# A change to a kernel

A Trainium2 kernel in Tile. Each change is traced through the code before it is run; then its result is given, and at the end why.

## The inputs

From the reference program:

~~~python
D_MODEL = 1024
BATCH = 1
SEQ = 1024
DEPTH = 1
N_META = 16
GDN_HEADS = D_MODEL // 256
GDN_DK = 128
GDN_DV = 128
FOX_HEADS = D_MODEL // 128
FOX_DH = 64
D_MIX = GDN_HEADS * GDN_DV + FOX_HEADS * FOX_DH
CONV_K = 4
CHUNK = 64
BLOCK_Q = 128
D_FF = -(-8 * D_MODEL // (3 * 256)) * 256
EPS = 1e-6
MASK_VALUE = -1e30
GDN_QKV = 2 * GDN_HEADS * GDN_DK + GDN_HEADS * GDN_DV
IN_SIZES = (GDN_HEADS * GDN_DK, GDN_HEADS * GDN_DK, GDN_HEADS * GDN_DV, GDN_HEADS * GDN_DV,
            GDN_HEADS, GDN_HEADS,
            FOX_HEADS * FOX_DH, FOX_HEADS * FOX_DH, FOX_HEADS * FOX_DH, FOX_HEADS)
D_IN = sum(IN_SIZES)
IN_SPLITS = tuple(int(s) for s in np.cumsum(IN_SIZES)[:-1])
kernel_name = "hymba_gdn_fox_hybrid_layer"
_drawn_inputs = setup_inputs
def setup_inputs(seed: int = 0) -> dict:
    key = jax.random.key(seed)
    ks = jax.random.split(key, 15)
    nrm = jax.random.normal
    dt = jnp.exp(jax.random.uniform(ks[6], (DEPTH, GDN_HEADS), minval=math.log(1e-3), maxval=math.log(1e-1)))
    return {
        "x": nrm(ks[0], (BATCH, SEQ, D_MODEL), jnp.float32),
        "meta_tokens": nrm(ks[1], (N_META, D_MODEL), jnp.float32),
        "attn_norm_w": 1.0 + 0.02 * nrm(ks[2], (DEPTH, D_MODEL), jnp.float32),
        "w_in": nrm(ks[3], (DEPTH, D_MODEL, D_IN), jnp.float32) * D_MODEL ** -0.5,
        "conv_w": nrm(ks[4], (DEPTH, CONV_K, GDN_QKV), jnp.float32) * CONV_K ** -0.5,
        "a_log": jnp.log(jax.random.uniform(ks[5], (DEPTH, GDN_HEADS), minval=1.0, maxval=16.0)),
        "dt_bias": dt + jnp.log(-jnp.expm1(-dt)),
        "gdn_norm_w": 1.0 + 0.02 * nrm(ks[7], (DEPTH, GDN_DV), jnp.float32),
        "fgate_b": 2.0 + 0.5 * nrm(ks[8], (DEPTH, FOX_HEADS), jnp.float32),
        "w_out": nrm(ks[9], (DEPTH, D_MIX, D_MODEL), jnp.float32) * D_MIX ** -0.5,
        "ffn_norm_w": 1.0 + 0.02 * nrm(ks[10], (DEPTH, D_MODEL), jnp.float32),
        "w_gate": nrm(ks[11], (DEPTH, D_MODEL, D_FF), jnp.float32) * D_MODEL ** -0.5,
        "w_up": nrm(ks[12], (DEPTH, D_MODEL, D_FF), jnp.float32) * D_MODEL ** -0.5,
        "w_down": nrm(ks[13], (DEPTH, D_FF, D_MODEL), jnp.float32) * D_FF ** -0.5,
        "final_norm_w": 1.0 + 0.02 * nrm(ks[14], (D_MODEL,), jnp.float32),
    }
def setup_inputs(seed=0):
    import zlib
    import numpy as np
    out = dict(_drawn_inputs(seed))
    spreads = {}
    factors = {'attn_norm_w': 3.374, 'gdn_norm_w': 6.799, 'ffn_norm_w': 11.542, 'final_norm_w': 8.258}
    for name, (base, spread) in spreads.items():
        noise = np.random.default_rng([zlib.crc32(name.encode()), seed]).standard_normal(out[name].shape)
        drawn = base * np.exp(spread * noise) if base else spread * noise
        out[name] = __import__('jax').numpy.asarray(drawn.astype(out[name].dtype))
    for name, factor in factors.items():
        out[name] = (out[name] * factor).astype(out[name].dtype)
    return out
~~~

## The kernel

This version passes the check below. Parts that the changes do not touch are left out, as marked.

~~~python
import math
from contextlib import ExitStack
import concourse.bass as bass
import concourse.tile as tile
from concourse import mybir
from concourse._compat import with_exitstack
from concourse.masks import make_identity
F32 = mybir.dt.float32
F32R = mybir.dt.float32r
AF = mybir.ActivationFunctionType
ALU = mybir.AluOpType
AX = mybir.AxisListType
P = 128
D = 1024
KT = D // P
NM = 16
S = 1024
T = NM + S
NT = S // P
GH = 4
FH = 8
DH = 64
DFF = 2816
NFF = DFF // P
EPS = 1e-6
WMAX = 2112
GQ, GK, GV, GZ, FQ, FK, FV = 0, 512, 1024, 1536, 2056, 2568, 3080
TCH = ((0, 348), (348, 346), (694, 346))
GRP = 4
MMB = 3
@with_exitstack
def tile_hymba_layer(ctx, tc, x, meta, attn_norm_w, w_in, conv_w, a_log, dt_bias, gdn_norm_w,
                     fgate_b, w_out, ffn_norm_w, w_gate, w_up, w_down, final_norm_w, out,
                     dbg=None, stop=99):
    nc = tc.nc
    x, out, w_in, conv_w = x[0], out[0], w_in[0], conv_w[0]
    w_out, w_gate, w_up, w_down = w_out[0], w_gate[0], w_up[0], w_down[0]
    w_in_v = w_in.rearrange("(k p) n -> p k n", p=P)
    def dump(name, ap):
        if dbg and name in dbg:
            nc.sync.dma_start(dbg[name], ap)
    const = ctx.enter_context(tc.tile_pool(name="const", bufs=1))
    dram = ctx.enter_context(tc.tile_pool(name="dram", bufs=1, space=bass.MemoryType.DRAM))
    ps = ctx.enter_context(tc.tile_pool(name="ps", bufs=1, space=bass.MemoryType.PSUM))
    def bank(tag, bufs, name):
        return ps.tile([P, 512], F32, tag=tag, bufs=bufs, name=name)
    def ps_mm(name):
        return bank("mm", MMB, name)
    def ps_s(name):
        return bank("sp", 2, name)
    def ps_t(name):
        return bank("tp", 5 - MMB, name)
    def ps_v(name):
        return bank("pv", 1, name)
    ident = const.tile([P, P], F32, name="ident")
    make_identity(nc, ident)
    ones = const.tile([P, P], F32, name="ones")
    nc.gpsimd.memset(ones, 1.0)
    triu = const.tile([P, P], F32, name="triu")
# ... lines 60 to 62 left out
    mhalf = const.tile([P, 32], F32, name="mhalf")
    nc.gpsimd.memset(mhalf, -0.5)
    gc_d = dram.tile([GH, S], F32, name="gc_d")
    rk_d = dram.tile([GH, T], F32, name="rk_d")
    rec_d = dram.tile([NT, P, 8, GH, P], F32, name="rec_d")
    ad_d = dram.tile([4, GH, NT, 32, 32], F32, name="ad_d")
    td_d = dram.tile([4, GH, NT, 32, 32], F32, name="td_d")
    ud_d = dram.tile([4, GH, NT, 32, 32], F32, name="ud_d")
    am_d = dram.tile([GH, NM, NM], F32, name="am_d")
    um_d = dram.tile([GH, NM, NM], F32, name="um_d")
    q_d = dram.tile([4, 2, P, S], F32, name="q_d")
    k_d = dram.tile([4, P, 2, T], F32, name="k_d")
    v_d = dram.tile([FH, T, P], F32, name="v_d")
    c_d = dram.tile([FH, T], F32, name="c_d")
    o_d = dram.tile([12, P, S], F32, name="o_d")
    ri_d = dram.tile([FH, S], F32, name="ri_d")
    wraw = ctx.enter_context(tc.tile_pool(name="wraw", bufs=2))
    wsp = ctx.enter_context(tc.tile_pool(name="wsp", bufs=2))
    def split(dst_hi, dst_lo, src):
        nc.scalar.copy(dst_hi, src)
        nc.vector.tensor_sub(dst_lo, src, dst_hi.bitcast(F32))
    def load_w(parts, name):
        n = sum(m for _, m in parts)
        raw = wraw.tile([P, WMAX], F32, tag="raw", name=f"raw_{name}")
        o = 0
        for src, m in parts:
            d = raw[:, o:o + m]
            if len(src.shape) == 3:
                d = d.rearrange("p (k c) -> p k c", k=src.shape[1])
            nc.sync.dma_start(d, src)
            o += m
        hi = wsp.tile([P, WMAX], F32R, tag="whi", name=f"whi_{name}")
        lo = wsp.tile([P, WMAX], F32R, tag="wlo", name=f"wlo_{name}")
        split(hi[:, :n], lo[:, :n], raw[:, :n])
        return hi, lo
    def win_block(c0, n, name):
        hi, lo = load_w([(w_in_v[:, :, c0:c0 + n], KT * n)], name)
        v = lambda t: t[:, :KT * n].rearrange("p (k c) -> p k c", k=KT)
        return v(hi), v(lo)
    def mm3(dst, pairs):
        n = len(pairs)
        for i, (lh, ll, rh, rl) in enumerate(pairs):
            nc.tensor.matmul(dst, lh, rh, start=(i == 0), stop=False)
            nc.tensor.matmul(dst, lh, rl, start=False, stop=False)
            nc.tensor.matmul(dst, ll, rh, start=False, stop=(i == n - 1))
    def inv_rms(dst, ssq, n, scale, tmp):
        nc.vector.tensor_scalar(tmp, ssq, scale, EPS, op0=ALU.mult, op1=ALU.add)
        nc.gpsimd.tensor_tensor(dst, tmp, mhalf[:tmp.shape[0], :n], op=ALU.pow)
    def bcast(ap, shape):
        return ap.to_broadcast(shape) if hasattr(ap, "to_broadcast") else ap.broadcast_to(shape)
    uctx = ExitStack()
    upool = uctx.enter_context(tc.tile_pool(name="upool", bufs=1, side="right"))
    uh = upool.tile([P, KT, T], F32R, name="uh")
    ul = upool.tile([P, KT, T], F32R, name="ul")
    gpool = ctx.enter_context(tc.tile_pool(name="gpool", bufs=1))
    pre = ExitStack()
    xp = pre.enter_context(tc.tile_pool(name="xp", bufs=3))
    xc = pre.enter_context(tc.tile_pool(name="xc", bufs=1))
    nwb = xc.tile([P, D], F32, name="nwb")
    nc.sync.dma_start(nwb, attn_norm_w[0].partition_broadcast(P))
    def norm_to(src, rows, wb, hi, lo, col, pool, nm):
        junk = pool.tile([P, D], F32, tag="junk", name=f"jk_{nm}")
        st = pool.tile([P, 4], F32, tag="st", name=f"st_{nm}")
        nc.scalar.activation(junk[:rows], src[:rows], AF.Square, accum_out=st[:rows, 0:1])
        inv_rms(st[:rows, 2:3], st[:rows, 0:1], 1, 1.0 / D, st[:rows, 1:2])
        xn = pool.tile([P, D], F32, tag="xn", name=f"xn_{nm}")
        nc.vector.scalar_tensor_tensor(xn[:rows], src[:rows], st[:rows, 2:3], wb[:rows],
                                       op0=ALU.mult, op1=ALU.mult)
        for g in range(2):
            pt = ps_t(f"pt_{nm}_{g}")
            pv = pt.rearrange("p (a b) -> p a b", a=4)[:, :, :rows]
            for i in range(4):
                k = 4 * g + i
                nc.tensor.transpose(pv[:, i, :], xn[:rows, P * k:P * k + P], ident[:rows, :rows])
            split_dst = (hi[:, 4 * g:4 * g + 4, col:col + rows], lo[:, 4 * g:4 * g + 4, col:col + rows])
            split(split_dst[0], split_dst[1], pv)
    def tok_cols(t):
        return (0, NM) if t < 0 else (NM + P * t, P)
    def proj_tm(t, w, c0, n, name, tag=ps_mm):
        col, rows = tok_cols(t)
        acc = tag(name)
        mm3(acc[:rows, :n], [(uh[:, k, col:col + rows], ul[:, k, col:col + rows],
                              w[0][:, k, c0:c0 + n], w[1][:, k, c0:c0 + n]) for k in range(KT)])
        return acc
    def proj_fm(w, m0, c0, n, name):
        acc = ps_mm(name)
        mm3(acc[:, :n], [(w[0][:, k, m0:m0 + P], w[1][:, k, m0:m0 + P],
                          uh[:, k, c0:c0 + n], ul[:, k, c0:c0 + n]) for k in range(KT)])
        return acc
    gt = gpool.tile([P, NT + 1, 8], F32, name="gt")
    fr = gpool.tile([P, NT + 1, FH], F32, name="fr")
    nc.gpsimd.memset(gt[:, NT], 0.0)
    nc.gpsimd.memset(fr[:, NT], 0.0)
    zp = pre.enter_context(tc.tile_pool(name="zp", bufs=3))
    def load_norm(t):
        rows = NM if t < 0 else P
        xt = xp.tile([P, D], F32, tag="xt", name=f"xt_{t}")
        src = meta if t < 0 else x[P * t:P * t + P]
        nc.sync.dma_start(xt[:rows], src)
        norm_to(xt, rows, nwb, uh, ul, 0 if t < 0 else NM + P * t, xp, f"a{t}")
    w = None
    for t in range(NT):
# ... lines 165 to 167 left out
        acc = proj_tm(t, w, 0, 264, f"z1_{t}")
        nc.vector.tensor_copy(gt[:, t], acc[:, 256:264])
        zt = zp.tile([P, 256], F32, tag="zt", name=f"zt1_{t}")
        nc.scalar.activation(zt, acc[:, :256], AF.Silu)
        nc.sync.dma_start(rec_d[t, :, 7, 2:4], zt.rearrange("p (h c) -> p h c", h=2))
    load_norm(-1)
    dump("uh", uh.bitcast(F32))
    dump("ul", ul.bitcast(F32))
    acc = proj_tm(-1, w, 256, 8, "zg")
    nc.vector.tensor_copy(gt[:NM, NT], acc[:NM, :8])
    pre.close()
    def softplus(y, n, nm):
        sh = [P, NT + 1, n]
        a = gpool.tile(sh, F32, name=f"spa_{nm}")
        b = gpool.tile(sh, F32, name=f"spb_{nm}")
        u = gpool.tile(sh, F32, name=f"spu_{nm}")
        l = gpool.tile(sh, F32, name=f"spl_{nm}")
        V = nc.vector
        V.scalar_tensor_tensor(a, y, -1.0, y, op0=ALU.mult, op1=ALU.min)
        nc.scalar.activation(a, a, AF.Exp)
        V.tensor_scalar(u, a, 1.0, None, op0=ALU.add)
# ... lines 189 to 193 left out
        V.tensor_scalar(a, y, 0.0, None, op0=ALU.max)
        V.tensor_add(l, l, a)
        return l
    NS = NT + 1
    gsm = gpool.tile([P, 16], F32, name="gsm")
# ... lines 199 to 201 left out
    nea = gpool.tile([P, GH], F32, name="nea")
    euler = gpool.tile([P, GH], F32, name="euler")
# ... lines 204 to 206 left out
    beta = gpool.tile([P, NS, GH], F32, name="beta")
    nbeta = gpool.tile([P, NS, GH], F32, name="nbeta")
# ... lines 209 to 212 left out
    ya = gpool.tile([P, NS, GH], F32, name="ya")
# ... lines 214 to 216 left out
    gcs = gpool.tile([P, NS, GH], F32, name="gcs")
    gla = gpool.tile([P, NS, GH], F32, name="gla")
# ... lines 219 to 227 left out
    egc = gpool.tile([P, NS, GH], F32, name="egc")
    kdec = gpool.tile([P, NS, GH], F32, name="kdec")
    egl = gpool.tile([P, NS, GH], F32, name="egl")
    negc_ = gpool.tile([P, NS, GH], F32, name="negegc")
# ... lines 232 to 236 left out
    gch = gpool.tile([P, GH, NT], F32, name="gch")
# ... lines 238 to 240 left out
    gct = gpool.tile([32, P], F32, name="gct")
# ... lines 242 to 244 left out
    gcmt = gpool.tile([GH, NM], F32, name="gcmt")
    nc.vector.tensor_copy(gcmt, pg2[:GH, P:P + NM])
    gcm_d = dram.tile([GH, NM], F32, name="gcm_d")
    nc.sync.dma_start(gcm_d, gcmt)
    gcmr = gpool.tile([NM, GH, NM], F32, name="gcmr")
# ... lines 250 to 256 left out
    fp = uctx.enter_context(tc.tile_pool(name="fp", bufs=2, side="right"))
    gpc = ExitStack()
    gp = gpc.enter_context(tc.tile_pool(name="gp", bufs=1))
    cwr = gp.tile([48, P], F32, name="cwr")
# ... lines 261 to 263 left out
    cw = gpool.tile([P, 4, 12], F32, name="cw")
    nc.vector.tensor_copy(cw, pcw[:, :48].rearrange("p (i m) -> p i m", i=4))
    mkv_d = dram.tile([GH, NM, 2, P], F32, name="mkv_d")
    nam = gpool.tile([NM, GH, NM], F32, name="nam")
    rq = gpool.tile([P, GH, NT], F32, name="rq")
    rk = gpool.tile([P, GH, NS], F32, name="rk")
    recv = rec_d.rearrange("t p o h c -> p o h t c")
    def conv_silu(w, m0, m, dst, nm):
        xt = gp.tile([P, 3 + T], F32, tag="cx", bufs=2, name=f"cx_{nm}")
        nc.gpsimd.memset(xt[:, 0:3], 0.0)
        for c0, n in TCH:
            acc = proj_fm(w, m0, c0, n, f"pj_{nm}_{c0}")
            nc.scalar.copy(xt[:, 3 + c0:3 + c0 + n], acc[:, :n])
        y = gp.tile([P, T], F32, tag="cy", name=f"cy_{nm}")
        nc.vector.tensor_scalar(y, xt[:, 0:T], cw[:, 0, m:m + 1], None, op0=ALU.mult)
        for i in range(1, 4):
            nc.vector.scalar_tensor_tensor(y, xt[:, i:i + T], cw[:, i, m:m + 1], y,
                                           op0=ALU.mult, op1=ALU.add)
        nc.scalar.activation(dst, y, AF.Silu)
    def tr8(src, nm):
        pts = []
        for g in range(2):
            pt = ps_t(f"tr_{nm}_{g}")
            for i in range(4):
                c = NM + P * (4 * g + i)
                nc.tensor.transpose(pt[:, P * i:P * i + P], src[:, c:c + P], ident)
            pts.append(pt)
        return pts
    def v3(ap, n=NT):
        return ap.rearrange("p (t c) -> p t c", t=n)
    def gdn_pre(h, kq, vt):
        stat = gp.tile([P, 2 * NS], F32, tag="kst", bufs=2, name=f"kst_{h}")
        nc.gpsimd.memset(stat, 1.0)
        ktok = gp.tile([P, NT, P], F32, tag="ktok", name=f"ktok_{h}")
        sq = gp.tile([P, S], F32, tag="sq", name=f"sq_{h}")
# ... lines 299 to 305 left out
        mkv = gp.tile([NM, 2, P], F32, tag="mkv", name=f"mkv_{h}")
        nc.scalar.copy(mkv, pt[:NM, 0:2 * P].rearrange("p (a c) -> p a c", a=2))
        junk = gp.tile([NM, P], F32, tag="junkm", name=f"junkm_{h}")
        nc.scalar.activation(junk, mkv[:, 0], AF.Square, accum_out=stat[:NM, NT:NT + 1])
        sq = gp.tile([P, S], F32, tag="sq", name=f"sqq_{h}")
# ... lines 311 to 319 left out
        rkt = gp.tile([NT, P + NM], F32, tag="rkt", name=f"rkt_{h}")
# ... lines 321 to 324 left out
        rkr = gp.tile([P, T], F32, tag="rkr", name=f"rkr_{h}")
        nc.sync.dma_start(rkr, rk_d[h].partition_broadcast(P))
        nc.vector.tensor_mul(kq[:, 0], kq[:, 0], rkr)
        gcr = gp.tile([P, NT, P], F32, tag="gcr", name=f"gcr_{h}")
        nc.sync.dma_start(gcr, gc_d[h].partition_broadcast(P).rearrange("p (t c) -> p t c", c=P))
        e = gp.tile([P, NT, P], F32, tag="e", name=f"e_{h}")
# ... lines 331 to 334 left out
        na = gp.tile([P, NT, P], F32, tag="na", name=f"na_{h}")
# ... lines 336 to 351 left out
        kf = gp.tile([P, NT], F32, tag="kf", name=f"kf_{h}")
        nc.vector.tensor_mul(kf, rk[:, h, 0:NT], kdec[:, 0:NT, h])
        nc.gpsimd.tensor_tensor(ktok, ktok, kf[:, :, None].broadcast_to([P, NT, P]), op=ALU.mult)
        vtok = gp.tile([P, NT, P], F32, tag="sq", name=f"vtok_{h}")
# ... lines 356 to 369 left out
        em = gp.tile([NM, NM], F32, tag="em", name=f"em_{h}")
# ... lines 371 to 380 left out
    for hp in range(2):
        c = 2 * P * hp
        kqs = [gp.tile([P, 2, T], F32, tag="kq", bufs=3, name=f"kq_{2 * hp + i}") for i in range(2)]
        vts = [gp.tile([P, T], F32, tag="vt", bufs=2, name=f"vt_{2 * hp + i}") for i in range(2)]
# ... lines 385 to 395 left out
    nc.sync.dma_start(am_d.rearrange("h i j -> i h j"), nam)
    dump("rec", rec_d)
    dump("nam", nam)
    dump("rq", rq)
    gpc.close()
    if stop <= 2:
        uctx.close()
        return
    spf = ExitStack()
    sf = spf.enter_context(tc.tile_pool(name="sf", bufs=1))
    V = nc.vector
    def invert(a, n, npart, nm):
        u = sf.tile([npart, n, n], F32, name=f"inv_{nm}")
        pr = sf.tile([npart, n, n], F32, name=f"invp_{nm}")
        nc.gpsimd.memset(u, 0.0)
        nc.gpsimd.memset(u.rearrange("p j k -> p (j k)")[:, 0:n * n:n + 1], 1.0)
        for i in range(1, n):
            V.tensor_tensor(pr[:, 0:i, 0:i], u[:, 0:i, 0:i],
                            a[:, i:i + 1, 0:i].broadcast_to([npart, i, i]), op=ALU.mult)
            V.tensor_reduce(u[:, 0:i, i], pr[:, 0:i, 0:i], AX.X, ALU.add)
        return u
    am = sf.tile([GH, NM, NM], F32, name="am")
    nc.sync.dma_start(am, am_d)
    um = invert(am, NM, GH, "m")
    nc.sync.dma_start(um_d, um)
    ad = sf.tile([P, 32, 32], F32, name="ad")
    nc.sync.dma_start(ad, ad_d.rearrange("b h t i j -> (b h t) i j"))
    u32 = invert(ad, 32, P, "r")
    t32 = sf.tile([P, 32, 32], F32, name="t32")
    V.tensor_copy(t32, u32.rearrange("p j k -> p k j"))
    nc.sync.dma_start(ud_d.rearrange("b h t j k -> (b h t) j k"), u32)
    nc.sync.dma_start(td_d.rearrange("b h t j k -> (b h t) j k"), t32)
    spf.close()
    lvc = ExitStack()
    lp = lvc.enter_context(tc.tile_pool(name="lp", bufs=1))
    tb = lp.tile([P, GH, NT, 32], F32, name="tb")
    ubk = lp.tile([P, GH, NT, 32], F32, name="ubk")
    for b in range(4):
        r = slice(32 * b, 32 * b + 32)
        nc.sync.dma_start(ubk[r], ud_d[b].rearrange("h t j k -> j h t k"))
        if b % 2 == 0:
            nc.sync.dma_start(tb[r], td_d[b].rearrange("h t j k -> j h t k"))
    def b3(col):
        return col[:, :, None].broadcast_to([col.shape[0], GH, P])
    LB = 4
    def levels(t0):
        na = lp.tile([P, LB, GH, P], F32, tag="na", bufs=2, name=f"na_{t0}")
        nc.sync.dma_start(na, rec_d[t0:t0 + LB, :, 0].rearrange("t p h c -> p t h c"))
        u = lp.tile([P, LB, GH, P], F32, tag="u", bufs=2, name=f"u_{t0}")
        nc.gpsimd.memset(u, 0.0)
        for b in range(4):
            r = slice(32 * b, 32 * b + 32)
            eng = nc.scalar.copy if b % 2 else V.tensor_copy
            eng(u[r, :, :, r], ubk[r, :, t0:t0 + LB].rearrange("p h t k -> p t h k"))
        y = lp.tile([P, LB, GH, 32], F32, tag="y", bufs=2, name=f"y_{t0}")
        rq = [(slice(32 * b, 32 * b + 32), slice(32 * b + 32, 32 * b + 64), b) for b in (0, 2)]
        v4 = lambda ap: ap.rearrange("p (i h c) -> p i h c", i=LB, h=GH)
        py = v4(ps_s(f"py_{t0}"))
# ... lines 454 to 459 left out
        py = v4(ps_s(f"pu_{t0}"))
# ... lines 461 to 466 left out
        lo, hi = slice(0, 64), slice(64, 128)
        for i in range(LB):
# ... lines 469 to 474 left out
            t2 = lp.tile([64, 2, GH, 64], F32, tag="t2", bufs=2, name=f"t2_{t0}_{i}")
# ... lines 476 to 481 left out
            ub = lp.tile([P, GH, P], F32, tag="ub", bufs=2, name=f"ub_{t0}_{i}")
# ... lines 483 to 487 left out
    scc = ExitStack()
    sp = scc.enter_context(tc.tile_pool(name="sp", bufs=1))
    st = {}
    mtc = ExitStack()
    mp = mtc.enter_context(tc.tile_pool(name="mp", bufs=1))
    mkv = mp.tile([NM, GH, 2, P], F32, name="mkv")
    nc.sync.dma_start(mkv, mkv_d.rearrange("h s a c -> s h a c"))
    umt = mp.tile([NM, GH, NM], F32, name="umt")
    nc.sync.dma_start(umt, um_d.rearrange("h j k -> j h k"))
    def fox_proj(base, dst, chunks, off, scale, nm):
        for b in range(2):
            w = win_block(base + 256 * b, 256, f"{nm}{b}")
            for i in range(2):
                m = 2 * b + i
                for c0, n in chunks:
                    acc = proj_fm(w, P * i, c0, n, f"pj_{nm}{m}_{c0}")
                    hl = fp.tile([P, 2, 512], F32R, tag="fhl", name=f"fhl_{nm}{m}_{c0}")
                    nc.scalar.activation(hl[:, 0, :n], acc[:, :n], AF.Copy, scale=scale)
                    nc.vector.scalar_tensor_tensor(hl[:, 1, :n], acc[:, :n], scale, hl[:, 0, :n].bitcast(F32),
                                                   op0=ALU.mult, op1=ALU.subtract)
                    nc.sync.dma_start(dst(m)[:, :, c0 - off:c0 - off + n], hl[:, :, :n].bitcast(F32))
    w = win_block(GZ, 256, "z0")
    for t in range(NT):
        acc = proj_tm(t, w, 0, 256, f"z0_{t}")
        zt = fp.tile([P, 256], F32, tag="fvt", name=f"zt0_{t}")
        nc.scalar.activation(zt, acc[:, :256], AF.Silu)
        nc.sync.dma_start(rec_d[t, :, 7, 0:2], zt.rearrange("p (h c) -> p h c", h=2))
    for b in (1, 0):
        n = 256 + 8 * b
        w = win_block(FV + 256 * b, n, f"fv{b}")
        for t in range(-1, NT):
            col, rows = tok_cols(t)
            acc = proj_tm(t, w, 0, n, f"fv{b}_{t}")
            vt = fp.tile([P, 4, 2, DH], F32R, tag="fvt", name=f"fvt{b}_{t}")
            av = acc[:rows, :256].rearrange("p (h d) -> p h d", d=DH)
            split(vt[:rows, :, 0], vt[:rows, :, 1], av)
            nc.sync.dma_start(v_d[4 * b:4 * b + 4, col:col + rows].rearrange("h t d -> t h d"),
                              vt[:rows].rearrange("p h a d -> p h (a d)").bitcast(F32))
            if b:
                nc.vector.tensor_copy(fr[:rows, NT if t < 0 else t], acc[:rows, 256:264])
    yf = gpool.tile([P, NS, FH], F32, name="yf")
    nc.vector.scalar_tensor_tensor(yf, fr, -1.0, gsm[:, None, 8:16].broadcast_to([P, NS, FH]),
                                   op0=ALU.mult, op1=ALU.subtract)
    lf = softplus(yf, FH, "f")
    cs = gpool.tile([P, NS, FH], F32, name="cs")
    pc = ps_t("pc")
# ... lines 534 to 537 left out
    car = gpool.tile([P, NT + 1, FH], F32, name="car")
    nc.vector.tensor_copy(car[:, 0], pc[:, 128:136])
    for t in range(NT):
        nc.vector.tensor_add(car[:, t + 1], car[:, t], pc[:, 64 + 8 * t:72 + 8 * t])
    nc.vector.tensor_add(cs[:, 0:NT], car[:, 0:NT], pc[:, 0:64].rearrange("p (t h) -> p t h", h=FH))
    nc.vector.tensor_copy(cs[:NM, NT], pc[:NM, 136:144])
    ccol = gpool.tile([P, FH, NT], F32, name="ccol")
    nc.vector.tensor_copy(ccol, cs[:, 0:NT].rearrange("p t h -> p h t"))
    pc2 = ps_t("pc2")
    nc.tensor.transpose(pc2[:64, :P], ccol.rearrange("p h t -> p (h t)"), ident)
    nc.tensor.transpose(pc2[:FH, P:P + NM], cs[:NM, NT, :], ident[:NM, :NM])
    crow = gpool.tile([64, P + NM], F32, name="crow")
    nc.vector.tensor_copy(crow[:, :P], pc2[:64, :P])
    nc.vector.tensor_copy(crow[:FH, P:], pc2[:FH, P:P + NM])
    nc.sync.dma_start(c_d[:, NM:T].rearrange("h (t c) -> h t c", c=P), crow[:, :P])
    nc.sync.dma_start(c_d[:, 0:NM], crow[:FH, P:])
    fox_proj(FK, lambda m: k_d[m], TCH, 0, 1.0, "fk")
    fox_proj(FQ, lambda m: q_d[m].rearrange("a p c -> p a c"), ((NM, 512), (NM + 512, 512)), NM, -DH ** -0.5, "fq")
    uctx.close()
    dump("v", v_d)
    if stop <= 3:
        return
    def meta_state():
        ub = mp.tile([NM, GH, NM], F32, name="ubm")
# ... lines 562 to 565 left out
        vn = mp.tile([NM, GH, P], F32, name="vnm")
        nc.scalar.copy(vn, pv[:NM].rearrange("p (h c) -> p h c", h=GH))
        pd = ps_s("pdm")
        for h in range(GH):
            nc.tensor.matmul(pd[:, P * h:P * h + P], mkv[:, h, 0], vn[:, h], start=True, stop=True)
        s0 = sp.tile([P, GH, P], F32, tag="state", bufs=2, name="s_m")
        nc.scalar.copy(s0, pd.rearrange("p (h c) -> p h c", h=GH))
        st["s"] = s0
    meta_state()
    mtc.close()
    gnw = sp.tile([P, P], F32, name="gnw")
    nc.sync.dma_start(gnw, gdn_norm_w[0].partition_broadcast(P))
    def chunk(t):
        h3 = lambda ap: ap.rearrange("p (h c) -> p h c", h=GH)
        ra = sp.tile([P, 2, GH, P], F32, tag="ra", bufs=2, name=f"ra_{t}")
        nc.sync.dma_start(ra, rec_d[t, :, 1:3])
        rb = sp.tile([P, 2, GH, P], F32, tag="rb", bufs=2, name=f"rb_{t}")
        nc.sync.dma_start(rb, rec_d[t, :, 3:5])
        rc = sp.tile([P, 2, GH, P], F32, tag="rc", bufs=2, name=f"rc_{t}")
        nc.sync.dma_start(rc, rec_d[t, :, 5:7])
        zt = sp.tile([P, GH, P], F32, tag="zt", bufs=2, name=f"zt_{t}")
# ... lines 587 to 589 left out
        s = st["s"]
        p1 = ps_mm(f"p1_{t}")
        for h in range(GH):
            nc.tensor.matmul(p1[:, P * h:P * h + P], kt[:, h], s[:, h], start=True, stop=True)
        r = sp.tile([P, GH, P], F32, tag="r", bufs=1, name=f"r_{t}")
        for h in range(GH):
            V.scalar_tensor_tensor(r[:, h], p1[:, P * h:P * h + P], negc_[:, t, h:h + 1], vtk[:, h],
                                   op0=ALU.mult, op1=ALU.add)
        p2n = ps_mm(f"pvn_{t}")
        for h in range(GH):
            nc.tensor.matmul(p2n[:, P * h:P * h + P], ub[:, h], r[:, h], start=True, stop=True)
        vn = sp.tile([P, GH, P], F32, tag="vn", bufs=2, name=f"vn_{t}")
        nc.scalar.copy(vn, h3(p2n))
        if t < NT - 1:
            sg = sp.tile([P, GH, P], F32, tag="sg", bufs=1, name=f"sg_{t}")
            nc.gpsimd.tensor_tensor(sg, s, b3(egl[:, t]), op=ALU.mult)
            pd = ps_mm(f"pd_{t}")
            for h in range(GH):
                nc.tensor.matmul(pd[:, P * h:P * h + P], ktd[:, h], vn[:, h], start=True, stop=True)
            s1 = sp.tile([P, GH, P], F32, tag="state", bufs=2, name=f"s_{t}")
            V.tensor_add(s1, h3(pd), sg)
            st["s"] = s1
        po = ps_mm(f"po_{t}")
        for h in range(GH):
            nc.tensor.matmul(po[:, P * h:P * h + P], qt[:, h], s[:, h], start=True, stop=False)
            nc.tensor.matmul(po[:, P * h:P * h + P], qkd[:, h], vn[:, h], start=False, stop=True)
        oc = sp.tile([P, GH, P], F32, tag="oc", bufs=2, name=f"oc_{t}")
        nc.scalar.copy(oc, h3(po))
        return oc, zt
    def chunk_out(t, oc, zt):
        h3 = lambda ap: ap.rearrange("p (h c) -> p h c", h=GH)
        sq = sp.tile([P, GH, P], F32, tag="osq", bufs=1, name=f"osq_{t}")
        nc.scalar.activation(sq, oc, AF.Square)
        os = sp.tile([P, 4, GH], F32, tag="os", bufs=2, name=f"os_{t}")
        V.tensor_reduce(os[:, 0], sq, AX.X, ALU.add)
        rqs = os[:, 3]
        V.tensor_scalar(rqs, rq[:, :, t], P ** -0.5, None, op0=ALU.mult)
        V.tensor_mul(os[:, 1], os[:, 0], rqs)
        V.tensor_mul(os[:, 1], os[:, 1], rqs)
        inv_rms(os[:, 2], os[:, 1], GH, 1.0 / P, os[:, 0])
        V.tensor_mul(os[:, 2], os[:, 2], rqs)
        on = sp.tile([P, GH, P], F32, tag="on", bufs=1, name=f"on_{t}")
        V.tensor_tensor(on, oc, b3(os[:, 2]), op=ALU.mult)
        nc.gpsimd.tensor_tensor(on, on, zt, op=ALU.mult)
        pt = ps_mm(f"ot_{t}")
        for h in range(GH):
            nc.tensor.transpose(pt[:, P * h:P * h + P], on[:, h], ident)
        ot = sp.tile([P, GH, P], F32, tag="ot", bufs=1, name=f"ott_{t}")
        nc.scalar.copy(ot, h3(pt))
        nc.sync.dma_start(o_d[0:GH, :, P * t:P * t + P].rearrange("h p c -> p h c"), ot)
    atc = ExitStack()
    ap_ = atc.enter_context(tc.tile_pool(name="ap", bufs=1, side="right"))
    rsum = ap_.tile([P, FH, NT], F32, name="rsum")
    def att_head(h):
        m, hb = h // 2, h % 2
        rows = slice(DH * hb, DH * hb + DH)
        kk = ap_.tile([P, 2, T], F32R, tag="kk", bufs=2, name=f"kk_{h}")
        sa = ap_.tile([P, S], F32R, tag="sa", bufs=2, name=f"sa_{h}")
        for i in range(2):
            half = slice(DH * i, DH * i + DH)
            nc.sync.dma_start(sa[half].bitcast(F32), q_d[m, i, rows])
            nc.sync.dma_start(kk[half].bitcast(F32), k_d[m, rows])
        cr = ap_.tile([P, T], F32, tag="cr", bufs=2, name=f"cr_{h}")
        nc.sync.dma_start(cr, c_d[h].partition_broadcast(P))
        vt = ap_.tile([P, NT, P], F32R, tag="vt", bufs=2, name=f"avt_{h}")
        nc.sync.dma_start(vt.bitcast(F32), v_d[h, NM:T].rearrange("(t p) d -> p t d", p=P))
        vmt = ap_.tile([NM, P], F32R, tag="vmt", bufs=2, name=f"avm_{h}")
        nc.sync.dma_start(vmt.bitcast(F32), v_d[h, 0:NM])
        for g in range(NT // GRP):
            att_group(g, h, m, rows, kk, sa, cr, vt, vmt)
    def att_group(g, h, m, rows, kk, sa, cr, vt, vmt):
        nk = GRP * (g + 1)
        nm = f"{g}_{h}"
        pts = []
        for j in range(GRP * g, nk):
            n = NM + P * (j + 1)
            pr = ap_.tile([P, NM + P * nk], F32, tag=f"pr{g}", bufs=5, name=f"pr_{nm}_{j}")
            bi = ap_.tile([P, T], F32, tag="bi", bufs=2, name=f"bi_{nm}_{j}")
            nc.gpsimd.tensor_tensor(bi[:, :n], ccol[:, h, j:j + 1].broadcast_to([P, n]), cr[:, :n],
                                    op=ALU.subtract)
            nc.gpsimd.affine_select(bi[:, n - P:n], bi[:, n - P:n], pattern=[[-1, P]],
                                    compare_op=ALU.is_ge, fill=1e30, base=0, channel_multiplier=1)
            sm = ap_.tile([P, 8], F32, tag="sm", bufs=4, name=f"sm_{nm}_{j}")
            np_ = -(-n // 512)
            step = -(-n // np_ // 2) * 2
            q0 = P * j
            for i in range(np_):
                a, b = step * i, min(n, step * i + step)
                sc = ps_s(f"sc_{nm}_{j}_{i}")
                nc.tensor.matmul(sc[:, :b - a], sa[:, q0:q0 + P], kk[:, 0, a:b], start=True, stop=False)
                nc.tensor.matmul(sc[:, :b - a], sa[:, q0:q0 + P], kk[:, 1, a:b], start=False, stop=True)
                V.tensor_tensor_reduce(out=pr[:, a:b], in0=sc[:, :b - a], in1=bi[:, a:b], scale=1.0,
                                       scalar=3e38 if i == 0 else sm[:, i - 1:i], op0=ALU.add, op1=ALU.min,
                                       accum_out=sm[:, i:i + 1])
            nc.scalar.activation(pr[:, :n], pr[:, :n], AF.Exp, bias=sm[:, np_ - 1:np_], scale=-1.0,
                                 accum_out=rsum[:, h, j:j + 1])
            pts.append(pr)
        if nk == NT:
            att_sums(h)
        po = ps_v(f"po_{nm}")
        for kt in range(-1, nk):
            c0, rows_k = (0, NM) if kt < 0 else (NM + P * kt, P)
            j0 = max(0, kt - GRP * g)
            pt = ps_t(f"pt_{nm}_{kt}")
            for j in range(j0, GRP):
                nc.tensor.transpose(pt[:rows_k, P * j:P * j + P], pts[j][:, c0:c0 + rows_k], ident)
            ph = ap_.tile([P, 512], F32R, tag="ph", bufs=3, name=f"ph_{nm}_{kt}")
            pl = ap_.tile([P, 512], F32R, tag="pl", bufs=3, name=f"pl_{nm}_{kt}")
            q = slice(P * j0, 512)
            split(ph[:rows_k, q], pl[:rows_k, q], pt[:rows_k, q])
            lv = vmt if kt < 0 else vt[:, kt]
            nc.tensor.matmul(po[:, q], lv, ph[:rows_k, q], start=(kt < 0), stop=False)
            nc.tensor.matmul(po[:, q], lv, pl[:rows_k, q], start=False, stop=(kt == nk - 1))
        oa = ap_.tile([P, 512], F32, tag="oa", bufs=2, name=f"oa_{nm}")
        nc.scalar.copy(oa, po)
        for i in range(2):
            nc.sync.dma_start(o_d[GH + 4 * i + m, rows, 512 * g:512 * g + 512], oa[DH * i:DH * i + DH])
    def att_sums(h):
        rr = ap_.tile([P, NT], F32, tag="rr", bufs=2, name=f"rr_{h}")
        V.reciprocal(rr, rsum[:, h])
        pt = ps_t(f"prr_{h}")
        nc.tensor.transpose(pt[:NT, :P], rr, ident)
        rt = ap_.tile([NT, P], F32, tag="rt", bufs=2, name=f"rt_{h}")
        V.tensor_copy(rt, pt[:NT, :P])
        nc.sync.dma_start(ri_d[h].rearrange("(j c) -> j c", c=P), rt)
# ... lines 715 to 721 left out
    for h in range(FH):
        att_head(h)
    scc.close()
    dump("og", o_d[0:GH])
    dump("of", o_d[GH:])
    h_d = dram.tile([NT, P, D], F32, name="h_d")
    def norm2(src, wb, dst, pool, nm):
        sst = pool.tile([P, 4], F32, tag="st2", bufs=2, name=f"st2_{nm}")
        nc.scalar.activation(dst, src, AF.Square, accum_out=sst[:, 0:1])
        inv_rms(sst[:, 2:3], sst[:, 0:1], 1, 1.0 / D, sst[:, 1:2])
        V.scalar_tensor_tensor(dst, src, sst[:, 2:3], wb, op0=ALU.mult, op1=ALU.mult)
    def wout_w(k0, nb):
        return w_out[P * k0:P * k0 + 512, 512 * nb:512 * nb + 512].rearrange("(k p) n -> p k n", p=P)
    with tc.tile_pool(name="wo0", bufs=1) as wo:
        ogh = wo.tile([P, 4, S], F32R, name="ogh")
        ogl = wo.tile([P, 4, S], F32R, name="ogl")
        for tt in range(NT):
            of = wo.tile([P, 4, P], F32, tag="of", bufs=2, name=f"ofg_{tt}")
            cols = slice(P * tt, P * tt + P)
            nc.sync.dma_start(of, o_d[0:4, :, cols].rearrange("k p c -> p k c"))
            split(ogh[:, :, cols], ogl[:, :, cols], of)
        for nb in range(2):
            nbc = slice(512 * nb, 512 * nb + 512)
            hi, lo = load_w([(wout_w(0, nb), 2048)], f"wog{nb}")
            wv = [q[:, :2048].rearrange("p (k c) -> p k c", k=4) for q in (hi, lo)]
            for tt in range(NT):
                cols = slice(P * tt, P * tt + P)
                ht = wo.tile([P, 512], F32, tag="ht", bufs=3, name=f"ht_{tt}_{nb}")
                nc.sync.dma_start(ht, x[cols, nbc])
                acc = ps_mm(f"wog_{tt}_{nb}")
                mm3(acc, [(ogh[:, k, cols], ogl[:, k, cols], wv[0][:, k], wv[1][:, k]) for k in range(4)])
                V.tensor_add(ht, acc, ht)
                nc.sync.dma_start(h_d[tt, :, nbc], ht)
    atc.close()
    hp_ = ctx.enter_context(tc.tile_pool(name="hp", bufs=1))
    u2h = hp_.tile([P, KT, S], F32R, name="u2h")
    u2l = hp_.tile([P, KT, S], F32R, name="u2l")
    with tc.tile_pool(name="wo1", bufs=1, side="right") as wo:
        nwb2 = wo.tile([P, D], F32, name="nwb2")
        nc.sync.dma_start(nwb2, ffn_norm_w[0].partition_broadcast(P))
        ofs = {}
        def prep(tt):
            cols = slice(P * tt, P * tt + P)
            of = wo.tile([P, 8, P], F32, tag="of", bufs=2, name=f"of_{tt}")
            rb = wo.tile([P, 4, P], F32, tag="rb", bufs=2, name=f"rb_{tt}")
            nc.sync.dma_start(of, o_d[4:12, :, cols].rearrange("k p c -> p k c"))
            for i in range(2):
                nc.sync.dma_start(rb[DH * i:DH * i + DH],
                                  ri_d[:, cols].rearrange("(m i) c -> i m c", i=2)[i].partition_broadcast(DH))
            V.tensor_add(of[:, 0:4], of[:, 0:4], of[:, 4:8])
            V.tensor_mul(of[:, 0:4], of[:, 0:4], rb)
            oh = wo.tile([P, 4, P], F32R, tag="oh", bufs=3, name=f"oh_{tt}")
            ol = wo.tile([P, 4, P], F32R, tag="ol", bufs=3, name=f"ol_{tt}")
            split(oh, ol, of[:, 0:4])
            ofs[tt] = (oh, ol)
        prep(0)
        wfs = []
        for nb in range(2):
            hi, lo = load_w([(wout_w(4, nb), 2048)], f"wof{nb}")
            wfs.append([q[:, :2048].rearrange("p (k c) -> p k c", k=4) for q in (hi, lo)])
        prep(1)
        for tt in range(NT):
# ... lines 784 to 786 left out
            hs = wo.tile([P, D], F32, tag="hs", bufs=2, name=f"hs_{tt}")
            nc.sync.dma_start(hs, h_d[tt])
            for nb in range(2):
                wv = wfs[nb]
                acc = ps_mm(f"wof_{tt}_{nb}")
                mm3(acc, [(oh[:, k], ol[:, k], wv[0][:, k], wv[1][:, k]) for k in range(4)])
                hb = hs[:, 512 * nb:512 * nb + 512]
                V.tensor_add(hb, acc, hb)
            nc.sync.dma_start(h_d[tt], hs)
            xn = wo.tile([P, D], F32, tag="xn2", bufs=2, name=f"xn2_{tt}")
            norm2(hs, nwb2, xn, wo, f"f{tt}")
            for g in range(2):
                pt = ps_t(f"u2t_{tt}_{g}")
                pv = pt.rearrange("p (a b) -> p a b", a=4)
                for i in range(4):
                    k = 4 * g + i
                    nc.tensor.transpose(pv[:, i], xn[:, P * k:P * k + P], ident)
                split(u2h[:, 4 * g:4 * g + 4, P * tt:P * tt + P],
                      u2l[:, 4 * g:4 * g + 4, P * tt:P * tt + P], pv)
    dump("h1", h_d)
    if stop <= 6:
        return
    ff = ctx.enter_context(tc.tile_pool(name="ff", bufs=1, side="right"))
    w_g_v = w_gate.rearrange("(k p) n -> p k n", p=P)
    w_u_v = w_up.rearrange("(k p) n -> p k n", p=P)
    hs = ff.tile([P, NT, D], F32, name="hs")
    nc.sync.dma_start(hs, h_d.rearrange("t p d -> p t d"))
    fnw = ff.tile([P, D], F32, name="fnw")
    nc.sync.dma_start(fnw, final_norm_w.partition_broadcast(P))
    GF = 2
    for f0 in range(0, NFF, GF):
        acts, gus = [], []
        for f in range(f0, f0 + GF):
            c = P * f
            hi, lo = load_w([(w_g_v[:, :, c:c + P], D), (w_u_v[:, :, c:c + P], D)], f"gu{f}")
            gus.append([q[:, :2 * D].rearrange("p (s k c) -> p s k c", s=2, k=KT) for q in (hi, lo)])
            ah = ff.tile([P, S], F32R, tag="ah", bufs=4, name=f"ah_{f}")
            al = ff.tile([P, S], F32R, tag="al", bufs=4, name=f"al_{f}")
            acts.append((ah, al))
        order = [(i, hf) for i in range(GF) for hf in range(2)]
        if f0 == 0:
            order.sort(key=lambda p: p[1])
        for i, hf in order:
            (hv, lv), (ah, al), f = gus[i], acts[i], f0 + i
            cols = slice(512 * hf, 512 * hf + 512)
            pgt, pup = ps_mm(f"g_{f}_{hf}"), ps_s(f"u_{f}_{hf}")
            for j, acc in enumerate((pgt, pup)):
                mm3(acc, [(hv[:, j, k], lv[:, j, k], u2h[:, k, cols], u2l[:, k, cols])
                          for k in range(KT)])
            sg = ff.tile([P, 512], F32, tag="sg", bufs=2, name=f"sg_{f}_{hf}")
            nc.scalar.activation(sg, pgt, AF.Silu)
            V.tensor_mul(sg, pup, sg)
            split(ah[:, cols], al[:, cols], sg)
        hi, lo = load_w([(w_down[P * f0:P * (f0 + GF)].rearrange("(g p) n -> p g n", p=P), GF * D)],
                        f"wd{f0}")
        wv = [q[:, :GF * D].rearrange("p (g n) -> p g n", g=GF) for q in (hi, lo)]
        for tt in range(NT):
            tc_ = slice(P * tt, P * tt + P)
            for nb in range(2):
                cols = slice(512 * nb, 512 * nb + 512)
                acc = ps_t(f"d_{f0}_{tt}_{nb}")
                mm3(acc, [(acts[i][0][:, tc_], acts[i][1][:, tc_], wv[0][:, i, cols], wv[1][:, i, cols])
                          for i in range(GF)])
                V.tensor_add(hs[:, tt, cols], acc, hs[:, tt, cols])
            if f0 + GF == NFF:
                y = ff.tile([P, D], F32, tag="y", bufs=2, name=f"y_{tt}")
                norm2(hs[:, tt], fnw, y, ff, f"o{tt}")
                nc.sync.dma_start(out[P * tt:P * tt + P], y)
_INS = ["x", "meta_tokens", "attn_norm_w", "w_in", "conv_w", "a_log", "dt_bias", "gdn_norm_w", "fgate_b",
        "w_out", "ffn_norm_w", "w_gate", "w_up", "w_down", "final_norm_w"]
_OUTS = [((1, 1024, 1024), "float32")]
def kernel(**inputs):
    import numpy as np
    import concourse.bacc as bacc
    from concourse.bass_utils import run_bass_kernel_spmd
    nc = bacc.Bacc("TRN2", target_bir_lowering=False, num_devices=1)
    arrays, args = {}, []
    for name in _INS:
        a = np.ascontiguousarray(inputs[name])
        arrays[f"in_{name}_dram"] = a
        args.append(nc.dram_tensor(f"in_{name}_dram", a.shape, mybir.dt.from_np(a.dtype), kind="ExternalInput").ap())
    for i, (shape, dtype) in enumerate(_OUTS):
        args.append(nc.dram_tensor(f"out_{i}_dram", shape, mybir.dt.from_np(np.dtype(dtype)),
                                   kind="ExternalOutput").ap())
    with tile.TileContext(nc, schedule_with_timeline_sim=True) as tc:
        tile_hymba_layer(tc, *args)
    r = run_bass_kernel_spmd(nc, [arrays], core_ids=[0])
    return r.results[0]["out_0_dram"]
~~~

## The check

Each version is built for the chip and then run in the instruction-level simulator with its race detector on. The run must end, and the outputs must be finite and agree with the reference within bounds. A version can fail by a data race, a semaphore race, a deadlock, NaN or inf, wrong values, a read of memory that it has not written, or a refusal by the build. The simulator fills memory that was never written with NaN and refuses most reads of bytes that still belong to an earlier tile. Tile gives a tile its slot at its first write; tiles of one tag take their slots in the order in which the code first writes them, while other ready work may be reordered; a deadlock over slots is found when the kernel is built.

## Change 1, to the kernel above

~~~diff
--- before.py
+++ after.py
@@ -23,11 +23,11 @@
 DFF = 2816
 NFF = DFF // P
 EPS = 1e-6
-WMAX = 2112
+WMAX = 1056
 GQ, GK, GV, GZ, FQ, FK, FV = 0, 512, 1024, 1536, 2056, 2568, 3080
 TCH = ((0, 348), (348, 346), (694, 346))
 GRP = 4
-MMB = 3
+MMB = 2
 @with_exitstack
 def tile_hymba_layer(ctx, tc, x, meta, attn_norm_w, w_in, conv_w, a_log, dt_bias, gdn_norm_w,
                      fgate_b, w_out, ffn_norm_w, w_gate, w_up, w_down, final_norm_w, out,
@@ -77,7 +77,7 @@
     o_d = dram.tile([12, P, S], F32, name="o_d")
     ri_d = dram.tile([FH, S], F32, name="ri_d")
     wraw = ctx.enter_context(tc.tile_pool(name="wraw", bufs=2))
-    wsp = ctx.enter_context(tc.tile_pool(name="wsp", bufs=2))
+    wsp = ctx.enter_context(tc.tile_pool(name="wsp", bufs=4))
     def split(dst_hi, dst_lo, src):
         nc.scalar.copy(dst_hi, src)
         nc.vector.tensor_sub(dst_lo, src, dst_hi.bitcast(F32))
@@ -96,9 +96,13 @@
         split(hi[:, :n], lo[:, :n], raw[:, :n])
         return hi, lo
     def win_block(c0, n, name):
-        hi, lo = load_w([(w_in_v[:, :, c0:c0 + n], KT * n)], name)
-        v = lambda t: t[:, :KT * n].rearrange("p (k c) -> p k c", k=KT)
-        return v(hi), v(lo)
+        ws = ([], [])
+        for i in range(2):
+            k0 = KT // 2 * i
+            hl = load_w([(w_in_v[:, k0:k0 + KT // 2, c0:c0 + n], KT // 2 * n)], f"{name}_{i}")
+            for o, t in zip(ws, hl):
+                o.extend(t[:, n * k:n * k + n] for k in range(KT // 2))
+        return ws
     def mm3(dst, pairs):
         n = len(pairs)
         for i, (lh, ll, rh, rl) in enumerate(pairs):
@@ -142,11 +146,11 @@
         col, rows = tok_cols(t)
         acc = tag(name)
         mm3(acc[:rows, :n], [(uh[:, k, col:col + rows], ul[:, k, col:col + rows],
-                              w[0][:, k, c0:c0 + n], w[1][:, k, c0:c0 + n]) for k in range(KT)])
+                              w[0][k][:, c0:c0 + n], w[1][k][:, c0:c0 + n]) for k in range(KT)])
         return acc
     def proj_fm(w, m0, c0, n, name):
         acc = ps_mm(name)
-        mm3(acc[:, :n], [(w[0][:, k, m0:m0 + P], w[1][:, k, m0:m0 + P],
+        mm3(acc[:, :n], [(w[0][k][:, m0:m0 + P], w[1][k][:, m0:m0 + P],
                           uh[:, k, c0:c0 + n], ul[:, k, c0:c0 + n]) for k in range(KT)])
         return acc
     gt = gpool.tile([P, NT + 1, 8], F32, name="gt")
@@ -401,6 +405,8 @@
     if stop <= 2:
         uctx.close()
         return
+    akc = ExitStack()
+    ak = akc.enter_context(tc.tile_pool(name="ak", bufs=1))
     spf = ExitStack()
     sf = spf.enter_context(tc.tile_pool(name="sf", bufs=1))
     V = nc.vector
@@ -563,7 +569,7 @@
         pv = ps_s("pvm")
         for h in range(GH):
             nc.tensor.matmul(pv[:NM, P * h:P * h + P], ub[:, h], mkv[:, h, 1], start=True, stop=True)
-        vn = mp.tile([NM, GH, P], F32, name="vnm")
+        vn = sp.tile([P, GH, P], F32, tag="vn", bufs=2, name="vnm")[:NM]
         nc.scalar.copy(vn, pv[:NM].rearrange("p (h c) -> p h c", h=GH))
         pd = ps_s("pdm")
         for h in range(GH):
@@ -643,8 +649,8 @@
     def att_head(h):
         m, hb = h // 2, h % 2
         rows = slice(DH * hb, DH * hb + DH)
-        kk = ap_.tile([P, 2, T], F32R, tag="kk", bufs=2, name=f"kk_{h}")
-        sa = ap_.tile([P, S], F32R, tag="sa", bufs=2, name=f"sa_{h}")
+        kk = ak.tile([P, 2, T], F32R, tag="kk", bufs=2, name=f"kk_{h}")
+        sa = ak.tile([P, S], F32R, tag="sa", bufs=2, name=f"sa_{h}")
         for i in range(2):
             half = slice(DH * i, DH * i + DH)
             nc.sync.dma_start(sa[half].bitcast(F32), q_d[m, i, rows])
@@ -653,7 +659,7 @@
         nc.sync.dma_start(cr, c_d[h].partition_broadcast(P))
         vt = ap_.tile([P, NT, P], F32R, tag="vt", bufs=2, name=f"avt_{h}")
         nc.sync.dma_start(vt.bitcast(F32), v_d[h, NM:T].rearrange("(t p) d -> p t d", p=P))
-        vmt = ap_.tile([NM, P], F32R, tag="vmt", bufs=2, name=f"avm_{h}")
+        vmt = ak.tile([NM, P], F32R, tag="vmt", bufs=2, name=f"avm_{h}")
         nc.sync.dma_start(vmt.bitcast(F32), v_d[h, 0:NM])
         for g in range(NT // GRP):
             att_group(g, h, m, rows, kk, sa, cr, vt, vmt)
@@ -719,11 +725,6 @@
             chunk_out(t - 1, *prev)
         prev = cur
     chunk_out(NT - 1, *prev)
-    for h in range(FH):
-        att_head(h)
-    scc.close()
-    dump("og", o_d[0:GH])
-    dump("of", o_d[GH:])
     h_d = dram.tile([NT, P, D], F32, name="h_d")
     def norm2(src, wb, dst, pool, nm):
         sst = pool.tile([P, 4], F32, tag="st2", bufs=2, name=f"st2_{nm}")
@@ -731,28 +732,48 @@
         inv_rms(sst[:, 2:3], sst[:, 0:1], 1, 1.0 / D, sst[:, 1:2])
         V.scalar_tensor_tensor(dst, src, sst[:, 2:3], wb, op0=ALU.mult, op1=ALU.mult)
     def wout_w(k0, nb):
-        return w_out[P * k0:P * k0 + 512, 512 * nb:512 * nb + 512].rearrange("(k p) n -> p k n", p=P)
-    with tc.tile_pool(name="wo0", bufs=1) as wo:
-        ogh = wo.tile([P, 4, S], F32R, name="ogh")
-        ogl = wo.tile([P, 4, S], F32R, name="ogl")
-        for tt in range(NT):
-            of = wo.tile([P, 4, P], F32, tag="of", bufs=2, name=f"ofg_{tt}")
-            cols = slice(P * tt, P * tt + P)
-            nc.sync.dma_start(of, o_d[0:4, :, cols].rearrange("k p c -> p k c"))
-            split(ogh[:, :, cols], ogl[:, :, cols], of)
-        for nb in range(2):
-            nbc = slice(512 * nb, 512 * nb + 512)
-            hi, lo = load_w([(wout_w(0, nb), 2048)], f"wog{nb}")
-            wv = [q[:, :2048].rearrange("p (k c) -> p k c", k=4) for q in (hi, lo)]
-            for tt in range(NT):
-                cols = slice(P * tt, P * tt + P)
-                ht = wo.tile([P, 512], F32, tag="ht", bufs=3, name=f"ht_{tt}_{nb}")
-                nc.sync.dma_start(ht, x[cols, nbc])
-                acc = ps_mm(f"wog_{tt}_{nb}")
-                mm3(acc, [(ogh[:, k, cols], ogl[:, k, cols], wv[0][:, k], wv[1][:, k]) for k in range(4)])
-                V.tensor_add(ht, acc, ht)
-                nc.sync.dma_start(h_d[tt, :, nbc], ht)
+        return w_out[P * k0:P * k0 + 256, 512 * nb:512 * nb + 512].rearrange("(k p) n -> p k n", p=P)
+    FILL0 = 3
+    for h in range(FILL0):
+        att_head(h)
+    scc.close()
+    wo0c = ExitStack()
+    wo = wo0c.enter_context(tc.tile_pool(name="wo0", bufs=1))
+    ogh = wo.tile([P, 4, S], F32R, name="ogh")
+    ogl = wo.tile([P, 4, S], F32R, name="ogl")
+    for tt in range(NT):
+        of = wo.tile([P, 4, P], F32, tag="of", bufs=2, name=f"ofg_{tt}")
+        cols = slice(P * tt, P * tt + P)
+        nc.sync.dma_start(of, o_d[0:4, :, cols].rearrange("k p c -> p k c"))
+        split(ogh[:, :, cols], ogl[:, :, cols], of)
+    wvs = {}
+    def wout_gdn(nb, tt):
+        if tt == 0:
+            ws = ([], [])
+            for i in range(2):
+                hl = load_w([(wout_w(2 * i, nb), 1024)], f"wog{nb}{i}")
+                for o, t in zip(ws, hl):
+                    o.extend(t[:, 512 * k:512 * k + 512] for k in range(2))
+            wvs[nb] = ws
+        wv = wvs[nb]
+        cols, nbc = slice(P * tt, P * tt + P), slice(512 * nb, 512 * nb + 512)
+        ht = wo.tile([P, 512], F32, tag="ht", bufs=3, name=f"ht_{tt}_{nb}")
+        nc.sync.dma_start(ht, x[cols, nbc])
+        acc = ps_mm(f"wog_{tt}_{nb}")
+        mm3(acc, [(ogh[:, k, cols], ogl[:, k, cols], wv[0][k], wv[1][k]) for k in range(4)])
+        V.tensor_add(ht, acc, ht)
+        nc.sync.dma_start(h_d[tt, :, nbc], ht)
+    fills = [(nb, tt) for nb in range(2) for tt in range(NT)]
+    for h in range(FILL0, FH):
+        att_head(h)
+        left = FH - h
+        for _ in range(-(-len(fills) // left)):
+            wout_gdn(*fills.pop(0))
+    dump("og", o_d[0:GH])
+    dump("of", o_d[GH:])
+    wo0c.close()
     atc.close()
+    akc.close()
     hp_ = ctx.enter_context(tc.tile_pool(name="hp", bufs=1))
     u2h = hp_.tile([P, KT, S], F32R, name="u2h")
     u2l = hp_.tile([P, KT, S], F32R, name="u2l")
@@ -777,8 +798,13 @@
         prep(0)
         wfs = []
         for nb in range(2):
-            hi, lo = load_w([(wout_w(4, nb), 2048)], f"wof{nb}")
-            wfs.append([q[:, :2048].rearrange("p (k c) -> p k c", k=4) for q in (hi, lo)])
+            hi, lo = (wo.tile([P, 4, 512], F32R, name=f"wof{q}{nb}") for q in "hl")
+            for i in range(2):
+                raw = wraw.tile([P, WMAX], F32, tag="raw", name=f"raw_wof{nb}{i}")[:, :1024]
+                raw = raw.rearrange("p (k c) -> p k c", k=2)
+                nc.sync.dma_start(raw, wout_w(4 + 2 * i, nb))
+                split(hi[:, 2 * i:2 * i + 2], lo[:, 2 * i:2 * i + 2], raw)
+            wfs.append((hi, lo))
         prep(1)
         for tt in range(NT):
             if tt + 2 < NT:
@@ -818,8 +844,9 @@
         acts, gus = [], []
         for f in range(f0, f0 + GF):
             c = P * f
-            hi, lo = load_w([(w_g_v[:, :, c:c + P], D), (w_u_v[:, :, c:c + P], D)], f"gu{f}")
-            gus.append([q[:, :2 * D].rearrange("p (s k c) -> p s k c", s=2, k=KT) for q in (hi, lo)])
+            gus.append([[q[:, :D].rearrange("p (k c) -> p k c", k=KT) for q in
+                         load_w([(v[:, :, c:c + P], D)], f"{nm}{f}")]
+                        for v, nm in ((w_g_v, "g"), (w_u_v, "u"))])
             ah = ff.tile([P, S], F32R, tag="ah", bufs=4, name=f"ah_{f}")
             al = ff.tile([P, S], F32R, tag="al", bufs=4, name=f"al_{f}")
             acts.append((ah, al))
@@ -827,25 +854,23 @@
         if f0 == 0:
             order.sort(key=lambda p: p[1])
         for i, hf in order:
-            (hv, lv), (ah, al), f = gus[i], acts[i], f0 + i
+            (ah, al), f = acts[i], f0 + i
             cols = slice(512 * hf, 512 * hf + 512)
             pgt, pup = ps_mm(f"g_{f}_{hf}"), ps_s(f"u_{f}_{hf}")
-            for j, acc in enumerate((pgt, pup)):
-                mm3(acc, [(hv[:, j, k], lv[:, j, k], u2h[:, k, cols], u2l[:, k, cols])
+            for (hv, lv), acc in zip(gus[i], (pgt, pup)):
+                mm3(acc, [(hv[:, k], lv[:, k], u2h[:, k, cols], u2l[:, k, cols])
                           for k in range(KT)])
             sg = ff.tile([P, 512], F32, tag="sg", bufs=2, name=f"sg_{f}_{hf}")
             nc.scalar.activation(sg, pgt, AF.Silu)
             V.tensor_mul(sg, pup, sg)
             split(ah[:, cols], al[:, cols], sg)
-        hi, lo = load_w([(w_down[P * f0:P * (f0 + GF)].rearrange("(g p) n -> p g n", p=P), GF * D)],
-                        f"wd{f0}")
-        wv = [q[:, :GF * D].rearrange("p (g n) -> p g n", g=GF) for q in (hi, lo)]
+        wv = [load_w([(w_down[P * f:P * f + P], D)], f"wd{f}") for f in range(f0, f0 + GF)]
         for tt in range(NT):
             tc_ = slice(P * tt, P * tt + P)
             for nb in range(2):
                 cols = slice(512 * nb, 512 * nb + 512)
                 acc = ps_t(f"d_{f0}_{tt}_{nb}")
-                mm3(acc, [(acts[i][0][:, tc_], acts[i][1][:, tc_], wv[0][:, i, cols], wv[1][:, i, cols])
+                mm3(acc, [(acts[i][0][:, tc_], acts[i][1][:, tc_], wv[i][0][:, cols], wv[i][1][:, cols])
                           for i in range(GF)])
                 V.tensor_add(hs[:, tt, cols], acc, hs[:, tt, cols])
             if f0 + GF == NFF:
~~~

### Trace

1. The diff, hunk by hunk.
 - `WMAX` 2112→1056 (tags `raw`, `whi`, `wlo`); `MMB` 3→2 (PSUM tags `mm`, `tp`).
 - `wsp` bufs 2→4.
 - `win_block` returns two lists of eight slices; `proj_tm` and `proj_fm` index `w[0][k]`.
 - New left pool `ak`, opened before `sf`; `kk`, `sa`, `vmt` move into it.
 - `vnm` moves from `mp` to `sp` tag `vn`.
 - `wout_w` covers 256 rows. Heads 0 to 2 run, then `scc.close()`, then `wo0`, then heads 3 to 7 interleaved with `wout_gdn`.
 - `wof` weights go to untagged tiles in `wo1`, loaded through `raw`.
 - FFN gate, up and down weights are loaded one tile each.

2. PSUM. `bank("mm", MMB, ...)` gives 2, `sp` 2, `tp` 5-2 = 3, `pv` 1: eight 2 KiB banks, which is all that the Trainium skill's PSUM page gives per partition. Does two `mm` banks close a cycle? In `chunk`, p1 is freed by the writes of `r`, pvn by `vn`, pd by `s1`, po by `oc`, and each reader needs only earlier tiles. In the FFN, one `mm` and one `sp` tile are live per trip. `wout_gdn` uses one `mm`; `att_group` uses none. No printed site needs three. Some `mm` users may sit in left-out lines of gdn_pre and levels; those are not guessed at.

3. `win_block`. For n = 264, a half is 4·264 = 1056 columns, exactly `WMAX`. For n = 256 it is 1024. At i = 0, k0 = 0 and the source is `w_in_v[:, 0:4, ...]`; at i = 1, k0 = 4. `load_w` rearranges with `k=src.shape[1]` = 4, so column n·k+c holds local k. The slices `t[:, n*k:n*k+n]` for k = 0..3 are appended to `hi` and `lo` lists in order, giving list index 0..7 = global k. `zip(ws, hl)` pairs hi with hi. `w[0][k][:, 256:264]` for the `zg` call stays inside 264 columns. The generator is consumed by `extend` at once, so no late binding of `t`. Every matmul operand remains an F32R SBUF slice.

4. Weight slots. A block takes two of four `whi` slots, so two blocks are live, as two of two before. `raw` has two slots, each freed by its own `split`. FFN trip f0 = 0: g0, u0, g1, u1 fill four slots. wd0 then waits for the last matmul on g0, which is at (0,1) in the sorted order; that matmul waits for nothing of wd0. wd1 takes u0's slot. g2 follows when g1 is freed. The last trip f0 = 20 takes its slots in the same way, in unsorted order and with no g tile to follow. No cycle.

5. FFN indices. `w_g_v[:, :, c:c + P]` is [128, 8, 128], 1024 columns; `gus[i]` is [[hi, lo], [hi, lo]], unpacked by `for (hv, lv), acc in zip(gus[i], (pgt, pup))`: gate to pgt, up to pup. `w_down[P * f:P * f + P]` is 2-D [128, 1024], so `load_w` skips the rearrange. `wv[i][0][:, cols]` pairs f0+i with `acts[i]`. Agreed.

6. Output projection, recurrent half. `wout_w(2 * i, nb)` gives rows 0-255, then 256-511; slices of 512 columns give `wv[0][0..3]`. Fill counts: 16 fills; h = 3 has left = 5, ceil 4, 12 remain; h = 4 takes 3, 9 remain; h = 5, 6, 7 take 3 each, ending at 0. No pop from an empty list, none skipped. At (0,0) and (1,0), `tt == 0` fills `wvs[nb]` before its reads. `wo` in the closure is `wo0` on all sixteen calls, since the later `with ... as wo` comes after.

7. Does the early `scc.close()` cut anything live? Users of `sp` are `meta_state`, the load of `gnw`, `chunk` and `chunk_out`; the last is `chunk_out(NT - 1, *prev)`, before it. Heads 3 to 7 use `ap_`, `ak`, `ccol`, `ident`, PSUM and DRAM. `wo0` then reuses those bytes after earlier accessors, all earlier in program order. `ofg` reads `o_d[0:4]`, written by `chunk_out`; heads write `o_d[4:12]`. `h_d` is written over all tt and both nb before `nc.sync.dma_start(hs, h_d[tt])`. The DMA page says only a completion semaphore orders dependent DMAs; these pass through Tile tiles (`dram.tile`), whose dependencies are tracked.

8. Pool order. Left stack: gpool, `ak`, then sf, lp, sp, mp, wo0 in turn; `wo0c.close()` precedes `akc.close()`, and `hp` opens after both. Right: upool and fp close before ap, ap before wo1. Where lp closes falls in left-out lines; it opened before sp in the passing code too, and no hunk alters it.

9. Space, at its tightest with sp, mp, ak and the right pools open, in bytes per partition.
 - const 512·3+128 = 1664; wraw 2·4224 = 8448; wsp 8·4224 = 33792; printed gpool tiles 7072. Sum 50976.
 - ak: kk 2·8320, sa 2·4096, vmt 2·512 = 25856. Left base 76832.
 - right: uh and ul 66560, fp 8192+4096 = 12288. Sum 78848.
 - sp: ra, rb, rc 24576; zt, vn, state, oc 16384; r, sg, osq, on, ot 10240; os 128; gnw 512. Sum 51840.
 - mp: mkv 4096, umt 256, ubm 256 = 4608.
 Total 212128 against about 208 KiB. Rounding tiles to 32 bytes adds about 256 (the 144-byte and 16-byte gpool tiles), leaving about 600. With `vnm` (2048) still in `mp` it would not fit, so the move of `vnm` buys exactly this. A tile in a left-out line could consume the rest; the printed lines fit.

10. Other phases. lp sums to 4096·2+16384·2+4096·3 = 53248, below sp+mp's 56448. With ap (74048) and sp: 76832+51840+74048 = 202720. wo0 at 43008 is smaller than sp. wo1 with 32768 of new `wof` tiles is about 77900; with 50976 and hp's 65536 about 194400. ff at about 82000 gives about 198500. All fit.

11. `vnm`. `sp.tile([P, GH, P], ..., tag="vn", bufs=2)[:NM]` is written on 16 partitions by `nc.scalar.copy(vn, ...)`, and `vn[:, h]` reads the same 16. Partitions 16-127 of the tile stay unwritten and unread. chunk 0's `vn` is the second tile of the tag; no wait cycle.

12. `wof` tiles. Names wofh0, wofl0, wofh1, wofl1 are distinct, and all four must live together in a bufs=1 pool. Would they share one tag? They have no assigned single variable, and the name is what identifies an untagged tile, so four slots result; this rests on the naming rule. Writes: i = 0 fills k 0-1 from rows 512-767, i = 1 fills k 2-3 from rows 768-1023; reads `wv[0][:, k]` for k = 0..3 follow. `raw` uses 1024 of 1056 columns, written by the DMA before `split`.

13. `ak` tiles: `sa` and `kk` halves 0-63 and 64-127 are both loaded for i = 0, 1, so all partitions are written before the score matmuls. `vmt` is fully loaded. Two slots per tag, heads in order. Closed.

14. Weighing. No index, slot or ordering fault was found. The riskiest access is the early reuse of `sp` bytes by `ogh`/`ogl`, closed by `chunk_out(NT - 1, *prev)` standing before `scc.close()`. What remains is the roughly 600-byte margin in step 9 and PSUM users in left-out lines. The forecast is that the version passes, with a space refusal as the main alternative.

Verdict before the run: it passes the check (chance of passing: 84 in 100).

### Result

The version passed the check.

## Why change 1 passed

A near version was refused by the build:

~~~text
ValueError: Not enough space for pool "mp" with 6.5 kb per partition, max_allocated=0 in MemoryType.SB. There was 4.9375 kb per partition left
  Pool allocated at kernel.py:498
  line 897, in kernel: tile_hymba_layer(tc, *args)
~~~

From that version to this one:

~~~diff
--- before.py
+++ after.py
@@ -570,5 +570,5 @@
         for h in range(GH):
             nc.tensor.matmul(pv[:NM, P * h:P * h + P], ub[:, h], mkv[:, h, 1], start=True, stop=True)
-        vn = mp.tile([NM, GH, P], F32, name="vnm")
+        vn = sp.tile([P, GH, P], F32, tag="vn", bufs=2, name="vnm")[:NM]
         nc.scalar.copy(vn, pv[:NM].rearrange("p (h c) -> p h c", h=GH))
         pd = ps_s("pdm")
~~~

The likeliest place to break was SBUF space while `mp` is open. `uctx` (`uh`, `ul`, `fp`) and `sp` are then still open, and the change adds `ak`: two slots each of `kk`, `sa` and `vmt`, 16640 + 8192 + 1024 = 25856 bytes per partition. Those tiles stood in `ap_`, which opens only after `uctx.close()` and `mtc.close()`. Narrower weight tiles pay back part: `wraw` and `wsp` together fall from 50688 to 42240 bytes.

The near version differs only in keeping `vn = mp.tile([NM, GH, P], F32, name="vnm")`. Its `mp` holds `mkv` 4096, `umt` 256, `ubm` 256 and `vnm` 2048 bytes: 6656, the message's 6.5 kb, against 4.9375 kb (5056 bytes) left.

The line `vn = sp.tile([P, GH, P], F32, tag="vn", bufs=2, name="vnm")[:NM]` borrows a slot that `chunk` already requires, so `sp` does not grow and `mp` needs 4608 bytes. That leaves 448. Only 16 partitions are written and read.

The deciding rule, that every open pool must fit in the partition, comes from the message; the sizes come from the code.

On a chip. No chip run of this version is shown, and a pass in the simulator leaves that open.

The trace in hindsight. Step 9 decided it: it found the tightest moment and saw that the `vnm` move makes the fit. Its margin is wrong there and in step 14: "leaving about 600" and "roughly 600-byte margin" should be 448 bytes, 5056 left by the message less 4608 for `mp`. The printed sum with its rounding agrees with the message if the room is 160 bytes below a full 208 KiB. Step 9 warned of left-out tiles, step 2 of unseen `mm` users, step 8 of where `lp` closes; the pass settles these for the build. Step 12 rested on a guess about tags of the `wof` tiles, which the pass also supports.

To carry over. When a change opens a pool earlier so that its tiles overlap pools that used to be closed, add up bytes at the moment when the open pools together take the most bytes; a short-lived tile moved onto an existing tag of equal slot size adds nothing there.
